# A change to a kernel

A Trainium2 kernel in raw Bass. Each change is traced through the code before it is run; then its result is given, and at the end why.

## The inputs

From the reference program:

~~~python
D_MODEL = 1024
BATCH = 1
SEQ = 1024
DEPTH = 2
A_HEADS = 4
A_QK_DIM = 64
A_V_DIM = 2 * A_QK_DIM
A_QK_COLS = A_HEADS * 2 * A_QK_DIM
A_WIDTH = A_HEADS * A_V_DIM
ROPE_THETA = 500000.0
ROPE_DIM = A_QK_DIM // 4
Q_BLOCK = 128
NEG_INF = -1e30
C_WIDTH = 512
CONV_WIDTH = 3
R_HEADS = 4
R_QK_DIM = 64
R_V_DIM = 2 * R_QK_DIM
R_QK_COLS = R_HEADS * R_QK_DIM
R_WIDTH = R_HEADS * R_V_DIM
R_CHUNK = 128
RET_THETA = 10000.0
N_BRANCH = 3
BRANCH_WIDTH = 512
EPS = 1e-6
SPLIT_SIZES = (A_QK_COLS, A_QK_COLS, A_WIDTH, A_WIDTH,
               C_WIDTH, C_WIDTH, C_WIDTH, C_WIDTH,
               R_QK_COLS, R_QK_COLS, R_WIDTH, R_WIDTH,
               N_BRANCH * D_MODEL)
IN_COLS = sum(SPLIT_SIZES)
D_MIX = D_MODEL
CONV_WIDTH_2 = D_MIX // 4
CONV_GROUPS = 4
CONV_K = 31
MLA_HEADS = 8
MLA_NOPE = 64
MLA_ROPE = 32
MLA_QK = MLA_NOPE + MLA_ROPE
MLA_V = 64
MLA_WIDTH = MLA_HEADS * MLA_V
Q_LORA = 768
KV_LORA = 256
ROPE_THETA_2 = 10000.0
SG_HEADS = 4
SG_CHUNK = 128
def setup_inputs(seed=0):
    out = dict(first_inputs(seed))
    for name, value in second_inputs(seed + 1).items():
        if name != "x":
            out[name + "_2"] = value
    return out
def setup_inputs(seed=0):
    import zlib
    import numpy as np
    out = dict(_drawn_inputs(seed))
    spreads = {}
    factors = {'attn_subln_g': 8.0,
     'final_norm_g': 3.452,
     'conv_b_2': 4.823,
     'conv_ln_g_2': 35.232,
     'conv_ln_b_2': 64.0,
     'conv_pw_b_2': 45.36,
     'q_norm_g_2': 4.593,
     'qk_q_g_2': 5.279,
     'qk_k_g_2': 4.459,
     'sg_ln_g_2': 64.0,
     'sg_ln_b_2': 200.0,
     'sg_b_2': 6.468,
     'branch_norm_g_2': 5.282}
    for name, (base, spread) in spreads.items():
        noise = np.random.default_rng([zlib.crc32(name.encode()), seed]).standard_normal(out[name].shape)
        drawn = base * np.exp(spread * noise) if base else spread * noise
        out[name] = __import__('jax').numpy.asarray(drawn.astype(out[name].dtype))
    for name, factor in factors.items():
        out[name] = (out[name] * factor).astype(out[name].dtype)
    return out
~~~

## The kernel

This version passes the check below. Parts that the changes do not touch are left out, as marked.

~~~python
from contextlib import ExitStack
import numpy as np
import concourse.bass as bass
from concourse import mybir
F32 = mybir.dt.float32
F32R = mybir.dt.float32r
BF16 = mybir.dt.bfloat16
ALU = mybir.AluOpType
ACT = mybir.ActivationFunctionType
AX_X = mybir.AxisListType.X
class Group:
    pass
P = 128
SEQ, D_MODEL, DEPTH = 1024, 1024, 2
KT = D_MODEL // P
NT = SEQ // P
HALF = SEQ // 2
EPS = 1e-6
NEG = -1e30
HEADS = 4
A_QK = 64
B1_TILES = 4
R_CHUNK = 128
M_HEADS, M_NOPE, M_ROPE, M_V = 8, 64, 32, 64
M_QK = M_NOPE + M_ROPE
# ... lines 26 to 39 stand in the diff
B2_PRELUDE = [("q", 0, 0, 0), ("kv", 0, 0, 0), ("st", 0, 0, 0), ("ks", 0, 0, 0), ("q", 0, 1, 0), ("vt", 0, 0, 0),
              ("kv", 0, 1, 0), ("st", 0, 1, 0), ("ks", 0, 1, 0), ("q", 0, 0, 1), ("vt", 0, 1, 0), ("kv", 0, 0, 1),
              ("st", 0, 0, 1)]
B2_STEPS = [([], [("ks", 0, 0, 1)]),
# ... lines 44 to 92 left out
    for kind, h, half in all_pieces(B1_PRELUDE, B1_SLOTS, HEADS):
        if (kind in ("q", "k", "v", "z") or kind in EARLY) and half == 0:
# ... lines 95 to 124 left out
    for kind, p, sd, half in all_pair_pieces():
        if kind in ("q", "kv"):
# ... lines 127 to 141 left out
def uses_of_block1():
    a = [("s", h, q, c) for h in range(HEADS) for q in range(NT) for c in (0, 1)]
    t = []
    a += [x[0] for x in merge_panels(0)]
    a += conv_panels()
# ... lines 147 to 155 stand in the diff
    a = []
    for c in (0, 1):
# ... lines 158 to 183 left out
class Ring:
    def __init__(self, name, uses, sem, buffers=2):
# ... lines 186 to 188 left out
        self.filled_sem = sem(f"{name}_filled")
        self.drained_sem = [sem(f"{name}{b}_drained") for b in range(buffers)]
    def buf(self, use):
        return self.at[use] % self.buffers
    def filled(self, L, use, j=0):
        return self.filled_sem, L * self.n + self.at[use] + 1 + 2 * j
    def drained(self, L, use, j=0):
        u = self.at[use]
        return self.drained_sem[u % self.buffers], L * self.per[u % self.buffers] + u // self.buffers + 1 + j
    def before(self, use):
        return self.at[use] >= self.buffers
    def room(self, L, use, j=0):
        u = self.at[use]
        return self.drained_sem[u % self.buffers], L * self.per[u % self.buffers] + u // self.buffers + j
    def freed(self, use):
        return self.drained_sem[self.at[use] % self.buffers]
# ... lines 205 to 207 left out
class Tally:
    def __init__(self, sem, per_layer, before=0):
        self.sem, self.per, self.before = sem, per_layer, before
    def upto(self, L, k):
        return self.sem, L * self.per + k + self.before
class Chain:
    def __init__(self, sem, base=0):
        self.sem, self.k = sem, base
    def step(self, eng, ins):
        ins.then_inc(self.sem, 1)
        self.k += 1
        eng.wait_ge(self.sem, self.k)
# ... lines 220 to 246 left out
    n = 100
class K:
# ... lines 249 to 263 stand in the diff
            return top.enter_context(nc.semaphore(name))
        def sb(name, shape, dt=F32):
            return top.enter_context(nc.sbuf_tensor(name, shape, dt))
        X = sb("X", [P, KT, SEQ])
        Hhi = sb("Hhi", [P, KT, SEQ], F32R)
# ... lines 269 to 276 left out
        rope = sb("rope", [P, 2, SEQ])
# ... lines 278 to 281 left out
        psA = top.enter_context(nc.psum_tensor("psA", [P, 2, SEQ], F32))
        psT = top.enter_context(nc.psum_tensor("psT", [P, 2, SEQ], F32))
        env = Group()
        env.nc, env.x, env.par1, env.lamv, env.finalg, env.ng = nc, x, par1, lamv, finalg, ng
        env.par2, env.pww, env.sgw, env.sgb, env.consts = par2, pww, sgw, sgb, consts
        env.ropes, env.out, env.xs, env.X, env.Hhi, env.Hlo = ropes, out, xs, X, Hhi, Hlo
        env.Whi, env.Wlo, env.ident, env.ones, env.identb = Whi, Wlo, ident, ones, identb
        env.maskb, env.rope, env.epsc, env.psA, env.psT, env.sem, env.gg = maskb, rope, epsc, psA, psT, sem, gg
# ... lines 290 to 292 left out
        env.out_filled, env.x_ready = Tally(sem("out_filled"), 2 * KT), Tally(sem("x_ready"), 2 * KT)
        env.saved = [Tally(sem(f"saved{half}"), 16) for half in (0, 1)]
        env.sq_done, env.sq_added = Tally(sem("sq_done"), 2 * KT), Tally(sem("sq_added"), 2 * (KT - 1))
        env.summed, env.rstd = Tally(sem("summed"), 2), Tally(sem("rstd"), 2)
        env.h_scaled, env.h_hi, env.h_lo = (Tally(sem(n), 2 * KT) for n in ("h_scaled", "h_hi", "h_lo"))
        env.par2_in = sem("par2_in")
# ... lines 299 to 303 left out
        def _(sp):
            for (w_dram, panels, the_runs, base), inputs in zip(parts, (inputs1, inputs2)):
                inputs(sp)
                NP = len(panels)
                with sp.Fori(0, DEPTH) as L:
                    for p0, pairs, sizes, off in the_runs:
                        with sp.Fori(0, pairs) as i:
                            for b in (0, 1):
                                sp.wait_ge(s.w_split, L * NP + p0 + b + 1 + base + i * 2)
# ... lines 313 to 316 left out
        def _(pool):
# ... lines 318 to 320 left out
            for w_dram, panels, the_runs, base in parts:
                NP = len(panels)
                with pool.Fori(0, DEPTH) as L:
                    for p0, pairs, sizes, off in the_runs:
                        with pool.Fori(0, pairs) as i:
                            for b in (0, 1):
# ... lines 327 to 331 left out
                                pool.wait_ge(s.w_hi, L * NP + p0 + b + 1 + base + i * 2)
# ... lines 333 to 348 left out
def three_pass_half(pe, dst, whi, wlo, rhi, rlo, nk, M, half, begun, arrived=None):
# ... lines 350 to 361 left out
def three_pass(pe, ps, whi, wlo, rhi, rlo, nk, M, begun, first=True, last=True, arrived=None,
               order=None, tile_read=None):
    dst = halves(ps, M)
    order = order or range(nk)
    for k in order:
# ... lines 367 to 369 left out
        for w, r, end in ((whi, rhi, False), (whi, rlo, False), (wlo, rhi, True)):
            for h in (0, 1):
                mm = pe.matmul(dst[h], w[:, cols], r[k][:, h * HALF:(h + 1) * HALF],
                               start=first and k == order[0] and r is rhi and w is whi,
# ... lines 374 to 376 left out
                    begun = None
# ... lines 378 to 383 stand in the diff
def cols(half):
# ... lines 385 to 387 left out
def first_block(env):
    nc, X, Hhi, Hlo, rope, ident, ones = env.nc, env.X, env.Hhi, env.Hlo, env.rope, env.ident, env.ones
    psA, psT, identb, maskb, epsc = env.psA, env.psT, env.identb, env.maskb, env.epsc
    SCALE = A_QK ** -0.5
    with ExitStack() as ctx:
        def sem(name):
            return env.sem("b1_" + name)
        def sb(name, shape, dt=F32):
            return ctx.enter_context(nc.sbuf_tensor("b1_" + name, shape, dt))
        Bhi = sb("Bhi", [P, B1_TILES, SEQ], F32R)
        Blo = sb("Blo", [P, B1_TILES, SEQ], F32R)
        wk = sb("wk", [P, 8, SEQ])
        upad = sb("upad", [P, SEQ + 2])
        rraw = sb("rraw", [P, 2, SEQ])
# ... lines 402 to 420 stand in the diff
        av, f = uses_of_attention(B1_PRELUDE, B1_SLOTS, HEADS)
        AV = Ring("b1AV", av, env.sem, 1)
        F = Ring("b1F", f, env.sem, 3)
# ... lines 424 to 427 left out
        NP = len(P1)
# ... lines 429 to 435 stand in the diff
            sem(n) for n in ("tok_rs", "y_ready", "y_turned", "x_turned", "x_copied"))
        rope_in = Tally(sem("rope_in"), 2 * 16)
        x_back = [Tally(sem(f"x_back{n}"), 2 * 16) for n in range(KT)]
        sq2_done, sq2_added, summed2, mean2, root2, both, x_fin = (
            sem(n) for n in ("sq2_done", "sq2_added", "summed2", "mean2", "root2", "both", "x_fin"))
        lam_sum, lam_exp = Tally(sem("lam_sum"), 1), Tally(sem("lam_exp"), 1)
        rotated = Tally(sem("rotated"), 4 * HEADS)
# ... lines 443 to 448 left out
        rk_scaled, r_rot = Tally(sem("rk_scaled"), HEADS // 2), Tally(sem("r_rot"), HEADS)
# ... lines 450 to 452 left out
        AQ, AK, AVAL, Z = [wk[:, 0], wk[:, 4]], [wk[:, 1], wk[:, 5]], [wk[:, 2], wk[:, 6]], wk[:, 3]
        RAW = wk[:, 7]
        HELD = {("cx", 0): wk[:, 0], ("cb", 0): wk[:, 1], ("cx", 1): wk[:, 2], ("cb", 1): wk[:, 7]}
        CX, CB = ([HELD.get((n, c), wk[:, t]) for c in range(B1_TILES)] for n, t in (("cx", 4), ("cb", 5)))
        CZ, CONV = wk[:, 6], wk[:, 3]
        GATES = (4, 0)
# ... lines 459 to 465 stand in the diff
        OUT, RSTD, ROOT2 = [psA[:, b, 0:HALF] for b in (0, 1)], psT[:, 1, HALF:], psT[:, 1, 0:HALF]
        SQ, SQ2, MEAN2, ROOT1 = (psT[:, 1, 0:HALF], psT[:, 0, 0:HALF]), psT[:, 0, HALF:], rraw[:, 0, 0:HALF], rraw[:, 0, HALF:]
        def scaled_tile(L, half, t):
# ... lines 469 to 476 stand in the diff
        ZE = rtab[:, K.zeta - K.dmask:K.decay - K.dmask].rearrange("p (h c) -> p h c", h=2)
        DEC = rtab[:, K.decay - K.dmask:]
# ... lines 479 to 486 left out
        def rotations(h, kind, half):
            done = [("q", 0), ("k", 0), ("q", 1), ("k", 1)] if h == 0 else [("q", 0), ("q", 1), ("k", 0), ("k", 1)]
            return 4 * h + done.index((kind, half)) + 1
        def head_rows(h):
            return slice((h % 2) * A_QK, (h % 2 + 1) * A_QK)
        def ring_of(use):
            return (A, psA) if use in A.at else (T, psT)
        def load_inputs(sp):
            sp.dma_start(ident[:], env.consts[:, K.ident:K.ident + P]).then_inc(consts_in, 16)
            for t in range(4):
# ... lines 497 to 503 stand in the diff
            if half:
# ... lines 505 to 515 left out
        env.last_sums = last_sums
        def tensor(pe):
            def panel(L, name, rhi, rlo, nk=KT, j=0, arrived=None):
                p = PAN1[name]
                pe.wait_ge(s.w_split, L * NP + p + 3 + j * 2)
                if A.before(name):
                    pe.wait_ge(*A.room(L, name, j))
                three_pass(pe, psA[:, A.buf(name)], env.Whi[:, p % 2], env.Wlo[:, p % 2],
                           [rhi[:, k] for k in range(nk)], [rlo[:, k] for k in range(nk)], nk, P, s.panel_begun)\
                    .then_inc(A.filled_sem, 1)
            def full(dst, lhsT, rhs, start=True, stop=True):
                for h in (0, 1):
                    c = slice(h * HALF, (h + 1) * HALF)
                    mm = pe.matmul(dst[:, c], lhsT, rhs[:, c], start=start, stop=stop)
                return mm
            def turn(dst, src, blocks):
# ... lines 532 to 542 stand in the diff
                    use = ("s", h, q, c)
                    if A.before(use):
                        pe.wait_ge(*A.room(L, use))
                if q == 0:
                    pe.wait_ge(*rotated.upto(L, 4 * h + 4))
# ... lines 548 to 553 left out
                for c in (0, 1):
                    dst = psA[:, A.buf(("s", h, q, c))]
                    pe.matmul(dst[:, q * P:n], identb[:], maskb[:], start=False, stop=True)\
                        .then_inc(A.filled_sem, 1)
            def piece(L, use):
# ... lines 559 to 564 left out
                kind, h, half = use
                c, psF = slice(half * HALF, (half + 1) * HALF), bank(use)
# ... lines 567 to 574 stand in the diff
                    pe.wait_ge(*F.room(L, use))
                if kind in ("q", "k", "v", "z") or kind in EARLY:
                    mm = three_pass_half(pe, psF, env.Whi[:, p % 2], env.Wlo[:, p % 2],
# ... lines 578 to 585 stand in the diff
                    pe.wait_ge(*a_sq.upto(L, 2 * h + half + 1))
                    mm = pe.matmul(psF, ones[:], TMP, start=True, stop=True)
                mm.then_inc(F.filled_sem, 1)
            def values(L, h, g):
                for use in F.last_of(("t", h, 4 * g + 3, g), ("vt", h, 1)):
                    pe.wait_ge(*F.drained(L, use))
                if AV.before((h, g)):
                    pe.wait_ge(*AV.room(L, (h, g)))
# ... lines 594 to 597 left out
                mm.then_inc(AV.filled_sem, 1)
            def attention(L):
                for use in B1_PRELUDE:
                    piece(L, use)
                    if L == 0 and use == ("q", 0, 0):
                        turn_normed((4, 5))
# ... lines 604 to 610 stand in the diff
                    pe.wait_ge(setup, 1)
                scores(L, 0, 0)
                for h in range(HEADS):
                    for q in range(NT):
                        if q + 1 < NT:
                            scores(L, h, q + 1)
# ... lines 617 to 625 left out
                        for use in turns(h, q):
                            k0 = 4 * use[-1]
                            pe.wait_ge(*F.room(L, use))
                            turn(bank(use), PR[q % 2][0][:, k0 * P:], min(4, q + 1 - k0)).then_inc(F.filled_sem, 1)
# ... lines 630 to 639 left out
            def turn_keys(L, pr):
                use = ("ks", pr)
                pe.wait_ge(*rk_scaled.upto(L, pr + 1))
                pe.wait_ge(*T.room(L, use))
                turn(psT[:, T.buf(use)], KZ, NT).then_inc(T.filled_sem, 1)
            def turn_values(L, h):
                use = ("rvt", h)
                pe.wait_ge(*A.drained(L, ("rv", h)))
                pe.wait_ge(*T.room(L, use))
                turn(psT[:, T.buf(use)], R_RAWV, NT).then_inc(T.filled_sem, 1)
            def chunk_scores(L, h):
                use, rows = ("rs", h), head_rows(h)
                ring, ps = ring_of(use)
                pe.wait_ge(*r_rot.upto(L, 2 * (h // 2) + 2))
                pe.wait_ge(*ring.room(L, use))
# ... lines 655 to 657 left out
                mm.then_inc(ring.filled_sem, 1)
            def chunk_states(L, h):
                use, rows = ("kv", h), head_rows(h)
                pe.wait_ge(*T.drained(L, ("rvt", h)))
                if h % 2 == 0:
                    pe.wait_ge(*T.drained(L, ("ks", h // 2)))
                pe.wait_ge(*T.room(L, use))
# ... lines 665 to 668 left out
                mm.then_inc(T.filled_sem, 1)
            def chunk_outputs(L, h):
                use, rows = ("ro", h), head_rows(h)
                ring, ps = ring_of(use)
                pe.wait_ge(*ring.room(L, use))
                pe.wait_ge(*ring_of(("rs", h))[0].drained(L, ("rs", h)))
                pe.wait_ge(*T.drained(L, ("kv", h)))
# ... lines 676 to 680 left out
                mm.then_inc(ring.filled_sem, 1)
            def head_squares(L, h):
                use = ("rss", h)
                pe.wait_ge(*r_sq.upto(L, h + 1))
                pe.wait_ge(*T.room(L, use))
                full(psT[:, T.buf(use)], ones[:], RSQ).then_inc(T.filled_sem, 1)
            def turn_normed(tiles):
                for t in tiles:
# ... lines 689 to 691 left out
                    turn(psA[:, t % 2], Y[t % 2], KT).then_inc(y_turned, 1)
            def turn_tokens(half):
                for t in range(4 * half, 4 * half + 4):
                    if t < 2:
                        pe.wait_ge(*h_lo.upto(0, 14 + 2 * t))
                    else:
                        pe.wait_ge(x_copied, t - 1)
                    turn(psA[:, t % 2], XT[t], KT).then_inc(x_turned, 1)
            pe.wait_ge(consts_in, 48)
            turn_normed(range(4))
            for L in range(DEPTH):
# ... lines 703 to 705 left out
                    panel(L, name, Hhi, Hlo)
                merge(L, 1)
# ... lines 708 to 716 stand in the diff
                chunk_scores(L, 0)
                chunk_states(L, 0)
# ... lines 719 to 722 left out
                panel(L, ("rz", 1), Hhi, Hlo)
                chunk_scores(L, 1)
# ... lines 725 to 735 stand in the diff
                chunk_scores(L, 2)
                chunk_states(L, 2)
# ... lines 738 to 772 left out
        def scalar(act):
            def root(L, use, dst, mean, done, cols=SEQ):
                act.wait_ge(*T.filled(L, use))
# ... lines 776 to 778 left out
                act.activation(dst, dst, ACT.Exp, scale=-0.5).then_inc(done, 1)
            def take(L, use, dst, func=ACT.Copy, j=0):
                act.wait_ge(*A.filled(L, use, j))
                act.activation(dst, psA[:, A.buf(use)], func).then_inc(A.freed(use), 1)
            def exps(L, h, q):
                act.wait_ge(*nmax.upto(L, h * NT + q + 1))
                n = (q + 1) * P
                for c in (0, 1):
                    use = ("s", h, q, c)
                    act.activation(PR[q % 2][c][:, 0:n], psA[:, A.buf(use), 0:n], ACT.Exp,
                                   bias=negmax[:, q % 2, c:c + 1], scale=SCALE,
                                   accum_out=rowsum[:, q % 2, c:c + 1]).then_inc(A.freed(use), 1)
# ... lines 791 to 800 stand in the diff
                        act.wait_ge(*a_out.upto(L, 2 * h - 1 + half))
                    act.activation(Z[:, c], psF, ACT.Silu).then_inc(F.freed(use), 1)
                    act.preload_act_table_set("natural_log_exp_and_others")
                elif kind in EARLY:
                    act.wait_ge(*F.filled(L, use))
                    act.activation(HELD[EARLY[kind]][:, c], psF, ACT.Copy).then_inc(F.freed(use), 1)
                elif kind == "ss":
                    n = 2 * h + half
                    act.wait_ge(*F.filled(L, use))
                    act.activation(TMP, psF, ACT.Ln, bias=epsc[:, 0:1], scale=1.0 / P).then_inc(F.freed(use), 1)
                    act.wait_ge(*F.drained(L, use))
                    act.activation(TMP, TMP, ACT.Exp, scale=-0.5).then_inc(a_rs.sem, 1)
            def split(L, h, half):
                c = slice(half * HALF, (half + 1) * HALF)
                act.wait_ge(*a_out.upto(L, 2 * h + half + 1))
                act.activation(Bhi[:, h, c], TMP, ACT.Copy).then_inc(b_hi.sem, 1)
            def values(L, h, g):
                act.wait_ge(*AV.filled(L, (h, g)))
# ... lines 819 to 821 left out
            def attention(L):
                for use in B1_PRELUDE:
                    piece(L, use)
                    if use == ("q", 0, 0):
                        if L == 0:
                            high_tokens(4)
                            high_tokens(5)
                            act.dma_start(par[:], env.par1.rearrange("l p c -> p l c")).then_inc(params_in, 16)
# ... lines 830 to 832 left out
                    elif use == ("k", 0, 0):
                        if L == 0:
# ... lines 835 to 841 stand in the diff
                                high(L, 1, t)
# ... lines 843 to 847 left out
                    act.wait_ge(*saved[half].upto(L, 16))
# ... lines 849 to 855 stand in the diff
                for h in range(HEADS):
                    for q in range(NT):
# ... lines 858 to 869 left out
                        for use in turns(h, q):
                            k0, k1 = 4 * use[-1], min(q + 1, 4 * use[-1] + 4)
                            act.wait_ge(*F.filled(L, use))
                            act.activation(WT[:, k0:k1, (q % 4) * P:(q % 4 + 1) * P],
                                           bank(use)[:, 0:(k1 - k0) * P].rearrange("p (k c) -> p k c", c=P),
                                           ACT.Copy).then_inc(F.freed(use), 1)
# ... lines 876 to 886 left out
            def gates(L, i):
                with act.Fori(0, KT // 2) as jj:
                    for b in (0, 1):
                        use = ("gate", i, b)
                        act.wait_ge(*A.drained(L, ("branch", i, 0), jj * 2 + b - 2))
                        act.wait_ge(*A.filled(L, use, jj * 2))
                        act.activation(wk[:, GATES[i] + b], psA[:, A.buf(use)], ACT.Sigmoid)\
                            .then_inc(A.freed(use), 1)
            def keys(L, pr):
                act.wait_ge(*T.filled(L, ("ks", pr)))
                act.activation(KS, psT[:, T.buf(("ks", pr))], ACT.Copy).then_inc(T.freed(("ks", pr)), 1)
            def head_norm(L, h):
# ... lines 899 to 901 left out
                act.wait_ge(*ring.filled(L, use))
# ... lines 903 to 905 left out
                root(L, ("rss", h), RSQ, 1.0 / P, r_rs.sem)
# ... lines 907 to 917 left out
            def copy_tokens(half):
# ... lines 919 to 921 left out
                act.wait_ge(x_copied, 4 * half + 4)
# ... lines 923 to 933 left out
            def high(L, half, t):
                act.wait_ge(*h_scaled.upto(L - 1, half * KT + t + 1))
                act.activation(Hhi[:, t, cols(half)], scaled_tile(L, half, t), ACT.Copy).then_inc(h_hi.sem, 1)
# ... lines 937 to 939 left out
            act.dma_start(GAIN, env.ng.partition_broadcast(P)).then_inc(gain_in, 16)
            for t in range(4, NT):
                act.dma_start(XT[t], x_tiles[t]).then_inc(x_in[t], 16)
# ... lines 943 to 951 left out
            act.dma_start(rope[:], env.ropes[0]).then_inc(rope_in.sem, 16)
            for L in range(DEPTH):
# ... lines 954 to 956 left out
                act.wait_ge(*rotated.upto(L, 4 * HEADS))
                act.dma_start(rope[:], env.ropes[1]).then_inc(rope_in.sem, 16)
                gates(L, 0)
                for c in range(B1_TILES):
# ... lines 961 to 965 left out
                    if c > 1:
                        take(L, ("cb", c), CB[c])
                    take(L, ("cz", c), CZ, ACT.Silu)
                    act.wait_ge(*c_out.upto(L, c + 1))
# ... lines 970 to 986 stand in the diff
                take(L, ("rv", 3), R_RAWV)
                head_norm(L, 2)
                take(L, ("rz", 3), Z, ACT.Silu)
                take(L, ("gate", 2, 0), wk[:, 0], ACT.Sigmoid)
# ... lines 991 to 993 left out
                for j in range(KT):
                    act.wait_ge(*merged.upto(L, KT + j + 1))
                    act.activation(Hhi[:, j], X[:, j], ACT.Copy).then_inc(m_hi.sem, 1)
# ... lines 997 to 999 left out
                if L + 1 < DEPTH:
                    act.dma_start(rope[:], env.ropes[0]).then_inc(rope_in.sem, 16)
# ... lines 1002 to 1026 left out
            act.wait_ge(x_fin, KT)
            act.dma_start(xs_v[:, :, cols(0)], X[:, :, cols(0)]).then_inc(saved[0].sem, 16)
# ... lines 1029 to 1040 stand in the diff
                for c in (0, 1):
                    use = ("s", h, q, c)
                    dve.wait_ge(*A.filled(L, use))
                    step(dve.reduce_max(rowmax[:, c:c + 1], psA[:, A.buf(use), 0:n], AX_X))
                dve.tensor_scalar(negmax[:, q % 2], rowmax[:], -SCALE, None, ALU.mult).then_inc(nmax.sem, 1)
            def mix(L, h, q):
# ... lines 1047 to 1050 left out
                step(dve.reciprocal(inv[:, q % 2], rowsum[:, q % 2]))
                step(dve.tensor_scalar(p1, p1, inv[:, q % 2, 1:2], lam[:, 4:5], ALU.mult, ALU.mult))
                dve.scalar_tensor_tensor(out=p0, in0=p0, scalar=inv[:, q % 2, 0:1], in1=p1, op0=ALU.mult, op1=ALU.add)\
                    .then_inc(mixed.sem, 1)
# ... lines 1055 to 1068 stand in the diff
                elif kind == "ss":
                    n = 2 * h + half
# ... lines 1071 to 1081 left out
            def attention(L):
                for use in B1_PRELUDE:
                    piece(L, use)
                if L == 0:
                    dve.wait_ge(params_in, 32)
# ... lines 1087 to 1093 left out
                for h in range(HEADS):
                    for q in range(NT):
# ... lines 1096 to 1102 left out
                        done, late = late, []
# ... lines 1104 to 1153 left out
            def states(L, h):
                rows = head_rows(h)
                use = ("kv", h)
                kv = psT[:, T.buf(use)]
                dve.wait_ge(*T.filled(L, use))
                step(dve.tensor_copy(ST[rows, P:2 * P], kv[rows, 0:P]))
                for n in range(1, NT - 1):
                    ins = dve.scalar_tensor_tensor(out=ST[rows, (n + 1) * P:(n + 2) * P],
# ... lines 1162 to 1182 left out
            def layer_params(L):
                step(dve.tensor_copy(cur[:], par[:, L]))
                raw = lamraw[:, L].rearrange("p (m two c) -> p m two c", m=2, two=2)
# ... lines 1186 to 1249 left out
            dve.memset(upad[:, 0:2], 0.0).then_inc(dve_step.sem, 1)
            dve.wait_ge(dve_step.sem, 2)
            dve.wait_ge(consts_in, 48)
# ... lines 1253 to 1265 left out
            for L in range(DEPTH):
# ... lines 1267 to 1276 left out
                for c in range(B1_TILES):
                    dve.wait_ge(*A.filled(L, ("cc", c)))
# ... lines 1279 to 1293 left out
                    dve.wait_ge(*b_hi.upto(L, 8 + c + 1))
                    dve.tensor_tensor(Blo[:, c], CONV, Bhi[:, c].bitcast(F32), ALU.subtract)\
# ... lines 1296 to 1304 stand in the diff
                states(L, 0)
                values(L, 1)
# ... lines 1307 to 1315 stand in the diff
                states(L, 2)
# ... lines 1317 to 1351 left out
        env.last_finished = last_finished
        return load_inputs, tensor, scalar, vector
def second_block(env):
    nc, X, Hhi, Hlo, rope, ident, ones = env.nc, env.X, env.Hhi, env.Hlo, env.rope, env.ident, env.ones
    psA, psT, identb, maskb, epsc = env.psA, env.psT, env.identb, env.maskb, env.epsc
    SCALE = M_QK ** -0.5
    with ExitStack() as ctx:
        def sem(name):
            return env.sem("b2_" + name)
        def sb(name, shape, dt=F32):
            return ctx.enter_context(nc.sbuf_tensor("b2_" + name, shape, dt))
        wk = sb("wk", [P, 18, SEQ])
# ... lines 1364 to 1375 left out
        swapm = sb("swapm", [P, 2 * M_ROPE])
        causal = sb("causal", [P, P])
        a_uses, t_uses = uses_of_block2()
        A = Ring("b2A", a_uses, env.sem)
        T = Ring("b2T", t_uses, env.sem)
        av, f = uses_of_pairs()
        AV = Ring("b2AV", av, env.sem, 1)
        F = Ring("b2F", f, env.sem, 3)
# ... lines 1384 to 1428 left out
        Q, PR = [wk[:, 4], wk[:, 5]], [wk[:, 10], wk[:, 11]]
# ... lines 1430 to 1447 left out
        def col(k):
# ... lines 1449 to 1457 left out
        env.norm2 = par[:, 0, C2.norm:C2.norm + KT]
# ... lines 1459 to 1465 left out
        env.load_params2 = load_params
# ... lines 1467 to 1473 left out
        def tensor(pe):
            def panel(L, name, nk=KT, M=P, j=0, tiles=None, dst=None, done=None, first=True, last=True, arrived=None,
# ... lines 1476 to 1478 left out
                if dst is None:
                    if A.before(name):
                        pe.wait_ge(*A.room(L, name, j))
                    dst, done = psA[:, A.buf(name)], A.filled_sem
# ... lines 1483 to 1488 left out
            def full(dst, lhsT, rhs, start=True, stop=True):
                for h in (0, 1):
                    c = slice(h * HALF, (h + 1) * HALF)
                    mm = pe.matmul(dst[:, c], lhsT, rhs[:, c], start=start, stop=stop)
                return mm
# ... lines 1494 to 1516 left out
            def piece(L, use):
# ... lines 1518 to 1521 left out
                c, psF = slice(half * HALF, (half + 1) * HALF), bank(use)
# ... lines 1523 to 1532 left out
                else:
                    source = ("q" if kind == "st" else "kv", p, sd, half)
# ... lines 1535 to 1628 left out
            for L in range(DEPTH):
# ... lines 1630 to 1682 left out
                panel(L, ("kr", 1), KT // 2, P, tiles=range(KT // 2, KT), dst=psT[:, T.buf("kr")],
                      done=T.filled_sem, first=False)
# ... lines 1685 to 1715 left out
        def scalar(act):
# ... lines 1717 to 1723 left out
            def take(L, use, dst, func=ACT.Copy):
                act.wait_ge(*A.filled(L, use))
                act.activation(dst, psA[:, A.buf(use)], func).then_inc(A.freed(use), 1)
# ... lines 1727 to 1729 left out
            def latent(L, j):
# ... lines 1731 to 1733 left out
                first = j in (0, Q_LORA_T)
# ... lines 1735 to 1744 left out
            def piece(L, use):
                kind, p, sd, half = use
                c, psF = slice(half * HALF, (half + 1) * HALF), bank(use)
# ... lines 1748 to 1946 left out
        def vector(dve):
            def step(ins):
                dve_step.step(dve, ins)
# ... lines 1950 to 1966 left out
            def taps(L, t, k0, k1):
# ... lines 1968 to 1971 left out
                for k in range(max(k0, 1), k1):
                    ins = dve.scalar_tensor_tensor(out=YC[:, t], in0=ypad[:, t, k:k + SEQ],
# ... lines 1974 to 1996 left out
            def piece(L, use):
                kind, p, sd, half = use
                c, u, psF = slice(half * HALF, (half + 1) * HALF), half_at(p, sd, half), bank(use)
# ... lines 2000 to 2204 left out
def _tiles(v, n):
    return np.ascontiguousarray(v.reshape(n, P).T)
# ... lines 2207 to 2212 stand in the diff
    out = []
    for name, nk, m in P1:
        if name[0] == "branch":
            w = w_branch[name[1]][:, name[2] * P:(name[2] + 1) * P]
        elif name[0] == "out":
            w = w_out[:, name[1] * P:(name[1] + 1) * P]
# ... lines 2219 to 2224 stand in the diff
    starts = dict(zip(("a", "g", "zc", "cq", "ckv", "kr", "zm", "u", "v", "zs"),
                      np.cumsum([0, 256, 256, 256, 768, 256, 32, 512, 256, 256]).tolist()))
# ... lines 2227 to 2245 left out
    return np.concatenate(out, axis=1)
def _tables():
    f = np.float32
    t = np.zeros((P, K.n), f)
    idx = np.arange(P)
# ... lines 2251 to 2261 stand in the diff
    log_g = np.log(f(1.0) - f(2.0) ** (f(-5.0) - np.arange(HEADS, dtype=f))).astype(f)
    diff = (idx[None, :] - idx[:, None]).astype(f)
    scale = f(A_QK ** -0.5)
# ... lines 2265 to 2274 left out
    inv_a = f(500000.0) ** (-np.arange(0, 16, 2, dtype=f) / f(16))
    inv_r = f(1.0) / (f(10000.0) ** np.linspace(0.0, 1.0, 32, dtype=f))
    inv_m = f(10000.0) ** (-np.arange(16, dtype=f) / f(16))
# ... lines 2278 to 2284 stand in the diff
    ropes[2, M_QK:] = ropes[2, M_NOPE:M_QK, ::-1]
    return t, ropes
def _params1(norm_g, attn_subln_g, conv_w):
    out = np.zeros((DEPTH, P, C1.n), np.float32)
# ... lines 2289 to 2304 left out
        for col, v in ((C2.conv_b, conv_b), (C2.cln_g, cln_g), (C2.cln_b, cln_b), (C2.pwb, pwb),
                       (C2.sln_g, sln_g), (C2.sln_b, sln_b)):
# ... lines 2307 to 2315 left out
def kernel(x, norm_g, w_in, attn_lambda, attn_subln_g, conv_w, w_branch, w_out, final_norm_g, norm_g_2,
# ... lines 2317 to 2323 left out
    consts, ropes = _tables()
# ... lines 2325 to 2349 left out
~~~

## The check

Each version is built for the chip and then run in the instruction-level simulator with its race detector on. The run must end, and the outputs must be finite and agree with the reference within bounds. A version can fail by a data race, a semaphore race, a deadlock, NaN or inf, wrong values, a read of memory that it has not written, or a refusal by the build. The simulator fills memory that was never written with NaN and refuses most reads of bytes that still belong to an earlier tile.

## Change 1, to the kernel above

~~~diff
--- before.py
+++ after.py
@@ -26,14 +26,13 @@
 Q_LORA_T, KV_LORA_T = 6, 2
 CONV_K = 31
 PAD = CONV_K - 1
-B1_PRELUDE = [("q", 0, 0), ("k", 0, 0), ("sq", 0, 0), ("sk", 0, 0), ("q", 0, 1), ("k", 0, 1), ("sq", 0, 1),
-              ("sk", 0, 1), ("v", 0, 0), ("v", 0, 1)]
+B1_PRELUDE = [("q", 0, 0), ("k", 0, 0), ("q", 0, 1), ("k", 0, 1), ("v", 0, 0), ("v", 0, 1)]
 B1_SLOTS = [([("vt", 0, 0)], [("q", 1, 0), ("x0", 0, 0, True)]),
             ([("vt", 0, 1)], [("q", 1, 1), ("x0", 0, 1, True)]),
-            ([("sq", 1, 0)], [("k", 1, 0), ("b0", 0, 0, True), ("ss", -1, 1)]),
-            ([], [("sq", 1, 1), ("k", 1, 1), ("b0", 0, 1, True)]),
-            ([("sk", 1, 0)], [("z", 0, 0)]),
-            ([("sk", 1, 1)], [("z", 0, 1)]),
+            ([], [("k", 1, 0), ("b0", 0, 0, True), ("ss", -1, 1)]),
+            ([], [("k", 1, 1), ("b0", 0, 1, True)]),
+            ([], [("z", 0, 0)]),
+            ([], [("z", 0, 1)]),
             ([("v", 1, 0), ("x1", 0, 0, True)], [("ss", 0, 0), ("x1", 0, 1, True)]),
             ([("b1", 0, 0, True)], [("v", 1, 1), ("b1", 0, 1, True)])]
 EARLY = {"x0": ("cx", 0), "b0": ("cb", 0), "x1": ("cx", 1), "b1": ("cb", 1)}
@@ -147,9 +146,8 @@
     a += [x[0] for x in merge_panels(1)]
     a += [("rq", 0), ("rk", 0), ("rv", 0), ("rz", 0), ("rs", 0), ("rv", 1), ("ro", 0), ("rz", 1), ("rs", 1),
           ("rq", 1), ("ro", 1), ("rk", 1), ("rv", 2), ("rz", 2), ("rs", 2), ("rv", 3), ("ro", 2), ("rz", 3)]
-    t += [("swaprq", 0), ("swaprk", 0), ("ks", 0), ("rvt", 0), ("kv", 0), ("rvt", 1), ("rss", 0), ("kv", 1),
-          ("swaprq", 1), ("rss", 1), ("swaprk", 1), ("ks", 1), ("rvt", 2), ("kv", 2), ("rvt", 3), ("rss", 2),
-          ("rs", 3), ("kv", 3), ("ro", 3), ("rss", 3)]
+    t += [("ks", 0), ("rvt", 0), ("kv", 0), ("rvt", 1), ("rss", 0), ("kv", 1), ("rss", 1), ("ks", 1), ("rvt", 2),
+          ("kv", 2), ("rvt", 3), ("rss", 2), ("rs", 3), ("kv", 3), ("ro", 3), ("rss", 3)]
     a += [x[0] for x in merge_panels(2)]
     return a, t
 def uses_of_block2():
@@ -249,15 +247,13 @@
     ident = 0
     ones = 128
     mask = 256
-    swapa = 384
-    swapr = 512
-    swapm = 640
-    causal = 768
-    dmask = 896
-    xi = 896 + 512
-    zeta = 896 + 768
-    decay = 896 + 1024
-    n = 896 + 1024 + 2
+    swapm = 384
+    causal = 512
+    dmask = 640
+    xi = 640 + 512
+    zeta = 640 + 768
+    decay = 640 + 1024
+    n = 640 + 1024 + 2
 def build(nc, x, w1, par1, lamv, finalg, w2, par2, pww, sgw, sgb, consts, ropes, ng, out, xs):
     with ExitStack() as top:
         def sem(name):
@@ -378,6 +374,8 @@
         if tile_read is not None and k != order[-1]:
             mm.then_inc(tile_read, 1)
     return mm
+def exchange(half):
+    return [i ^ half if i < 2 * half else i for i in range(32)]
 OUTS = [(half, j) for half in (0, 1) for j in range(KT)]
 NORM_AT = {10: (0, 1), 11: (2, 3), 12: (4, 5), 13: (6, 7)}
 NORM_AT2 = {9: (0,), 10: (1,), 11: (2,), 12: (3,), 13: (4,), 14: (5,), 15: (6, 7)}
@@ -402,19 +400,17 @@
         par = sb("par", [P, DEPTH, C1.n])
         cur = sb("cur", [P, C1.n])
         fing = sb("fing", [P, KT])
-        lamraw = sb("lamraw", [P, DEPTH, 4 * A_QK])
         lamt = sb("lamt", [P, 2 * A_QK])
         lam = sb("lam", [P, 6])
         gcol = sb("gcol", [P, 1])
-        swapa = sb("swapa", [P, P])
-        swapr = sb("swapr", [P, P])
         rtab = sb("rtab", [P, K.n - K.dmask])
         rowmax = sb("rowmax", [P, 2])
         negmax = sb("negmax", [P, 2, 2])
         rowsum = sb("rowsum", [P, 2, 2])
         inv = sb("inv", [P, 2, 2])
         tok = sb("tok", [P, 2, NT])
-        first = sb("first", [P, SEQ])
+        first = sb("first", [P, 2, SEQ])
+        lamraw = first[:, 0, 0:DEPTH * 4 * A_QK].rearrange("p (l c) -> p l c", l=DEPTH)
         a_uses, t_uses = uses_of_block1()
         A = Ring("b1A", a_uses, env.sem)
         T = Ring("b1T", t_uses, env.sem)
@@ -429,7 +425,7 @@
         s, saved = env.s, env.saved
         out_filled, x_ready, sq_done, sq_added = env.out_filled, env.x_ready, env.sq_done, env.sq_added
         summed, rstd, h_scaled, h_hi, h_lo = env.summed, env.rstd, env.h_scaled, env.h_hi, env.h_lo
-        consts_in, params_in, swapa_in, rtab_in = (sem(n) for n in ("consts_in", "params_in", "swapa_in", "rtab_in"))
+        consts_in, params_in, rtab_in = (sem(n) for n in ("consts_in", "params_in", "rtab_in"))
         x_in = [sem(f"x_in{t}") for t in range(NT)]
         gain_in, setup, tok_step = sem("gain_in"), sem("setup"), Chain(sem("tok_step"))
         tok_rs, y_ready, y_turned, x_turned, x_copied = (
@@ -459,7 +455,7 @@
         WT = X[:, 0:4].rearrange("p a b -> p (a b)").rearrange("p (k q) -> p k q", k=NT)
         PR = [[X[:, 4], X[:, 5]], [X[:, 6], X[:, 7]]]
         TMP, ROT = upad[:, 2:2 + HALF], upad[:, 2 + HALF:]
-        XT = [first[:], upad[:, 2:]] + [wk[:, t] for t in range(2, NT)]
+        XT = [first[:, 0], first[:, 1]] + [wk[:, t] for t in range(2, NT)]
         Y, JUNK = [rtab[:, 0:D_MODEL], rraw[:, 0]], psT[:, 1]
         GAIN, MASK = rraw[:, 1], lamt[:]
         SQSUM, SQSUM2, BACK = wk[:, 7], upad[:, 2:], [wk[:, 3 + n // 2, cols(n % 2)] for n in range(KT)]
@@ -469,8 +465,8 @@
             if L == DEPTH and half:
                 return psT[:, 0, cols(t % 2)]
             return psA[:, t % 2, HALF:]
-        Q, KK, V, R_ROT = wk[:, 0], wk[:, 1], wk[:, 2], wk[:, 7]
-        RSQ, R_RAWQ, R_RAWK, R_RAWV = upad[:, 2:], rraw[:, 0], wk[:, 5], rraw[:, 1]
+        Q, KK, V = wk[:, 0], wk[:, 1], wk[:, 2]
+        RSQ, R_ROT, R_RAWV = upad[:, 2:], rraw[:, 0], rraw[:, 1]
         KZ, SM, KS, ST, QX = wk[:, 4], wk[:, 4], wk[:, 5], wk[:, 6], wk[:, 7]
         DM = rtab[:, 0:HEADS * P].rearrange("p (h c) -> p h c", h=HEADS)
         XI = rtab[:, K.xi - K.dmask:K.zeta - K.dmask].rearrange("p (h c) -> p h c", h=2)
@@ -497,7 +493,6 @@
                 sp.dma_start(XT[t], x_tiles[t]).then_inc(x_in[t], 16)
             for k, dst in ((K.ones, ones[:]), (K.mask, MASK)):
                 sp.dma_start(dst, env.consts[:, k:k + P]).then_inc(consts_in, 16)
-            sp.dma_start(swapa[:], env.consts[:, K.swapa:K.swapa + P]).then_inc(swapa_in, 16)
         env.r_rot, env.x_fin = r_rot, x_fin
         def last_sums(pe, half):
             pe.wait_ge(*sq_added.upto(DEPTH - 1, (KT - 1) * (half + 1)))
@@ -532,11 +527,6 @@
                 for i in range(blocks):
                     mm = pe.transpose(dst[:, i * P:(i + 1) * P], src[:, i * P:(i + 1) * P], ident[:])
                 return mm
-            def swap(L, use, raw, mat, raw_tile):
-                pe.wait_ge(*A.drained(L, raw))
-                if T.before(use):
-                    pe.wait_ge(*T.room(L, use))
-                full(psT[:, T.buf(use)], mat[:], raw_tile).then_inc(T.filled_sem, 1)
             def scores(L, h, q):
                 n = (q + 1) * P
                 for c in (0, 1):
@@ -567,8 +557,8 @@
                 if kind in ("q", "k", "v", "z") or kind in EARLY:
                     p = PAN1[panel_of(kind, h)]
                     pe.wait_ge(s.w_split, L * NP + p + 3)
-                if kind in ("sq", "sk", "vt"):
-                    source = ({"sq": "q", "sk": "k", "vt": "v"}[kind], h, half)
+                if kind == "vt":
+                    source = ("v", h, half)
                     if F.buf(source) != F.buf(use):
                         pe.wait_ge(*F.drained(L, source))
                 if F.before(use):
@@ -578,8 +568,6 @@
                                          [Hhi[:, k] for k in range(KT)], [Hlo[:, k] for k in range(KT)], KT, P,
                                          half, s.panel_begun if half == (kind == "k" and h == 0) else None,
                                          arrived if kind == "q" and h == 0 else None)
-                elif kind in ("sq", "sk"):
-                    mm = pe.matmul(psF, swapa[:], (AQ if kind == "sq" else AK)[h % 2][:, c], start=True, stop=True)
                 elif kind == "vt":
                     mm = turn(psF, RAW[:, c], NT // 2)
                 else:
@@ -604,7 +592,6 @@
                     elif L == 0 and use == ("k", 0, 0):
                         turn_normed((6, 7))
                         turn_tokens(0)
-                        pe.wait_ge(swapa_in, 16)
                     elif L == 0 and use == ("q", 0, 1):
                         turn_tokens(1)
                 if L == 0:
@@ -708,9 +695,6 @@
                 panel(L, ("rq", 0), Hhi, Hlo)
                 panel(L, ("rk", 0), Hhi, Hlo)
                 panel(L, ("rv", 0), Hhi, Hlo)
-                pe.wait_ge(rtab_in, 48)
-                swap(L, ("swaprq", 0), ("rq", 0), swapr, R_RAWQ)
-                swap(L, ("swaprk", 0), ("rk", 0), swapr, R_RAWK)
                 panel(L, ("rz", 0), Hhi, Hlo)
                 turn_keys(L, 0)
                 turn_values(L, 0)
@@ -725,11 +709,9 @@
                 chunk_states(L, 1)
                 panel(L, ("rq", 1), Hhi, Hlo)
                 chunk_outputs(L, 1)
-                swap(L, ("swaprq", 1), ("rq", 1), swapr, R_RAWQ)
                 head_squares(L, 1)
                 panel(L, ("rk", 1), Hhi, Hlo)
                 panel(L, ("rv", 2), Hhi, Hlo)
-                swap(L, ("swaprk", 1), ("rk", 1), swapr, R_RAWK)
                 panel(L, ("rz", 2), Hhi, Hlo)
                 turn_keys(L, 1)
                 turn_values(L, 2)
@@ -791,10 +773,9 @@
             def piece(L, use):
                 kind, h, half = use
                 c, psF = slice(half * HALF, (half + 1) * HALF), bank(use)
-                if kind in ("q", "k", "v"):
+                if kind == "v":
                     act.wait_ge(*F.filled(L, use))
-                    dst = {"q": AQ[h % 2], "k": AK[h % 2], "v": RAW}[kind]
-                    act.activation(dst[:, c], psF, ACT.Copy).then_inc(F.freed(use), 1)
+                    act.activation(RAW[:, c], psF, ACT.Copy).then_inc(F.freed(use), 1)
                 elif kind == "z":
                     act.wait_ge(*F.filled(L, use))
                     if h:
@@ -835,7 +816,7 @@
                             high_tokens(6)
                             high_tokens(7)
                             copy_tokens(0)
-                            act.dma_start(lamraw[:], env.lamv.rearrange("l c -> (l c)").partition_broadcast(P)
+                            act.dma_start(lamraw, env.lamv.rearrange("l c -> (l c)").partition_broadcast(P)
                                           .rearrange("p (l c) -> p l c", l=DEPTH)).then_inc(params_in, 16)
                         else:
                             for t in range(4, KT):
@@ -849,7 +830,6 @@
                 exps(L, 0, 0)
                 if L == 0:
                     act.dma_start(rtab[:], env.consts[:, K.dmask:K.n]).then_inc(rtab_in, 16)
-                    act.dma_start(swapr[:], env.consts[:, K.swapr:K.swapr + P]).then_inc(rtab_in, 16)
                     act.dma_start(fing[:], env.finalg).then_inc(rtab_in, 16)
                     env.load_params2(act)
                 late = []
@@ -970,17 +950,13 @@
                     act.activation(Bhi[:, c], CONV, ACT.Copy).then_inc(b_hi.sem, 1)
                 gates(L, 1)
                 act.wait_ge(*merged.upto(L, KT))
-                take(L, ("rq", 0), R_RAWQ)
-                take(L, ("rk", 0), R_RAWK)
                 take(L, ("rv", 0), R_RAWV)
                 take(L, ("rz", 0), Z, ACT.Silu)
                 keys(L, 0)
                 take(L, ("rv", 1), R_RAWV)
                 head_norm(L, 0)
                 take(L, ("rz", 1), Z, ACT.Silu)
-                take(L, ("rq", 1), R_RAWQ)
                 head_norm(L, 1)
-                take(L, ("rk", 1), R_RAWK)
                 take(L, ("rv", 2), R_RAWV)
                 take(L, ("rz", 2), Z, ACT.Silu)
                 keys(L, 1)
@@ -1029,12 +1005,15 @@
         def vector(dve):
             def step(ins):
                 dve_step.step(dve, ins)
-            def rotate(L, use, raw, raw_tile, dst, done):
-                dve.wait_ge(*A.drained(L, raw))
-                step(dve.tensor_tensor(dst, raw_tile, rope[:, 0], ALU.mult))
-                dve.wait_ge(*T.filled(L, use))
-                dve.tensor_tensor(R_ROT, psT[:, T.buf(use)], rope[:, 1], ALU.mult).then_inc(T.freed(use), 1)
-                dve.wait_ge(*T.drained(L, use))
+            def rotate(L, use, dst, done):
+                raw = psA[:, A.buf(use)]
+                dve.wait_ge(*A.filled(L, use))
+                if use[0] == "rk":
+                    dve.wait_ge(*r_rot.upto(L, 2 * use[1] + 1))
+                step(dve.stream_shuffle(R_ROT, raw, exchange(16)))
+                dve.tensor_tensor(dst, raw, rope[:, 0], ALU.mult).then_inc(A.freed(use), 1)
+                step(dve.tensor_tensor(R_ROT, R_ROT, rope[:, 1], ALU.mult))
+                dve.wait_ge(*A.drained(L, use))
                 dve.tensor_tensor(dst, dst, R_ROT, ALU.add).then_inc(done, 1)
             def maxima(L, h, q):
                 n = (q + 1) * P
@@ -1055,14 +1034,15 @@
             def piece(L, use):
                 kind, h, half = use
                 c, psF = slice(half * HALF, (half + 1) * HALF), bank(use)
-                if kind in ("sq", "sk"):
-                    dst = (AQ if kind == "sq" else AK)[h % 2][:, c]
+                if kind in ("q", "k"):
+                    dst = (AQ if kind == "q" else AK)[h % 2][:, c]
                     dve.wait_ge(*F.filled(L, use))
-                    dve.tensor_tensor(ROT, psF, rope[:, 1, c], ALU.mult).then_inc(F.freed(use), 1)
-                    step(dve.tensor_tensor(dst, dst, rope[:, 0, c], ALU.mult))
+                    step(dve.stream_shuffle(ROT, psF, exchange(8)))
+                    dve.tensor_tensor(dst, psF, rope[:, 0, c], ALU.mult).then_inc(F.freed(use), 1)
+                    step(dve.tensor_tensor(ROT, ROT, rope[:, 1, c], ALU.mult))
                     dve.wait_ge(*F.drained(L, use))
                     dve.tensor_tensor(dst, dst, ROT, ALU.add).then_inc(rotated.sem, 1)
-                    dve.wait_ge(*rotated.upto(L, rotations(h, kind[1], half)))
+                    dve.wait_ge(*rotated.upto(L, rotations(h, kind, half)))
                 elif kind == "vt":
                     dve.wait_ge(*F.filled(L, use))
                     dve.tensor_copy(AVAL[h % 2][:, c], psF).then_inc(F.freed(use), 1)
@@ -1296,9 +1276,9 @@
                         .then_inc(b_lo.sem, 1)
                 merge(L, 1)
                 dve.wait_ge(*rope_in.upto(L, 32))
-                rotate(L, ("swaprq", 0), ("rq", 0), R_RAWQ, Q, r_rot.sem)
-                rotate(L, ("swaprk", 0), ("rk", 0), R_RAWK, KK, r_rot.sem)
-                dve.wait_ge(rtab_in, 48)
+                rotate(L, ("rq", 0), Q, r_rot.sem)
+                rotate(L, ("rk", 0), KK, r_rot.sem)
+                dve.wait_ge(rtab_in, 32)
                 decayed(L, 0)
                 values(L, 0)
                 masked(L, 0)
@@ -1307,9 +1287,9 @@
                 head_tail(L, 0)
                 masked(L, 1)
                 states(L, 1)
-                rotate(L, ("swaprq", 1), ("rq", 1), R_RAWQ, Q, r_rot.sem)
+                rotate(L, ("rq", 1), Q, r_rot.sem)
                 head_tail(L, 1)
-                rotate(L, ("swaprk", 1), ("rk", 1), R_RAWK, KK, r_rot.sem)
+                rotate(L, ("rk", 1), KK, r_rot.sem)
                 decayed(L, 1)
                 values(L, 2)
                 masked(L, 2)
@@ -2207,6 +2187,7 @@
 def _panel(w, nk):
     m = w.shape[1]
     return w.reshape(nk, P, m).transpose(1, 0, 2).reshape(P, nk * m)
+PAIRED = np.r_[0:16, 32:48, 16:32, 48:64]
 def _pack1(w_in, w_branch, w_out):
     starts = dict(zip(("aq", "ak", "av", "az", "cx", "cb", "cc", "cz", "rq", "rk", "rv", "rz", "gate"),
                       np.cumsum([0, 512, 512, 512, 512, 512, 512, 512, 512, 256, 256, 512, 512]).tolist()))
@@ -2219,6 +2200,8 @@
         else:
             c = starts[name[0]] + (name[1] * D_MODEL + name[2] * P if name[0] == "gate" else name[1] * P)
             w = w_in[:, c:c + P]
+            if name[0] in ("rq", "rk"):
+                w = w[:, np.r_[PAIRED, A_QK + PAIRED]]
         out.append(_panel(w, nk))
     return np.concatenate(out, axis=1)
 def _pack2(w_in, w_uq, w_ukv, w_out):
@@ -2251,11 +2234,6 @@
     t[:, K.ident:K.ident + P] = np.eye(P)
     t[:, K.ones:K.ones + P] = 1
     t[:, K.mask:K.mask + P] = np.where(idx[None, :] <= idx[:, None], 0.0, NEG)
-    for col, size, half in ((K.swapa, 64, 8), (K.swapr, 64, 32)):
-        for m in range(P):
-            r = m % size
-            if r < 2 * half:
-                t[m - r + (r + half) % (2 * half), col + m] = 1
     for r in range(M_ROPE):
         t[M_NOPE + (r + 16) % 32, [K.swapm + r, K.swapm + M_ROPE + r]] = 1
     t[:, K.causal:K.causal + P] = idx[:, None] <= idx[None, :]
@@ -2278,7 +2256,7 @@
     for n, inv, half, size, base in ((0, inv_a, 8, 64, 0), (1, inv_r, 32, 64, 0), (2, inv_m, 16, 128, 64)):
         ang = (pos[None, :] * inv[:, None].astype(f)).astype(f)
         for m in range(P):
-            r = (m - base) % size
+            r = PAIRED[m % size] if n == 1 else (m - base) % size
             if m >= base and r < 2 * half:
                 ropes[n, m, 0] = np.cos(ang[r % half])
                 ropes[n, m, 1] = np.sin(ang[r % half]) * (-1 if r < half else 1)
~~~

### Trace

1. Hunks in order.
 - `B1_PRELUDE`/`B1_SLOTS`: the `sq`, `sk` pieces go, so the F ring (3 buffers) is renumbered.
 - `uses_of_block1`: four `swap*` uses leave the T ring, 20 to 16.
 - `K`: `swapa`, `swapr` go and offsets fall by 256.
 - `exchange(half)`: a 32-entry index list.
 - Buffers: `first` doubles, `lamraw` becomes a view of `first[:, 0]`, `swapa`, `swapr` go, `XT[1]` moves to `first[:, 1]`, `R_ROT` moves from `wk[:, 7]` to `rraw[:, 0]`, `R_RAWQ`, `R_RAWK` go.
 - Loads, PE: swap DMAs, swap matmuls and their waits go.
 - ACT: copies of q, k, rq, rk go.
 - DVE: `rotate` and `piece` read PSUM and use `stream_shuffle`; `rtab_in` 48 becomes 32.
 - Host: `PAIRED` reorders rq, rk columns and `ropes[1]`.

2. Is the shuffle the right permutation? `exchange(8)` gives i^8 for i below 16, identity above. In a 64-row head, rows 0–15 exchange 0↔8, as `swapa` did. Rows 32–47 are exchanged too, but the printed loop fills sine only for r<16, so finite values there meet whatever the table starts with; its initialisation is left out. `exchange(16)` swaps 0–15 with 16–31 in each quadrant. `PAIRED` puts original 0–15, 32–47 in the first quadrant and 16–31, 48–63 in the second, so position 0 (r=0) meets position 16 (r=32) and position 63 (r=63) meets position 47 (r=31). `r = PAIRED[m % size]` gives angle r%32 and negative sign for r<32. That agrees at both ends and in the middle.

3. Does anything else see the reordered features? Scores contract q and k under one order. States take rows from the same k order and outputs contract them with q. Decay depends on head and token, not feature. `A_QK + PAIRED` keeps each head in its own 64 columns. The order cancels.

4. Is the new operand legal? The Trainium skill's VectorE page gives STREAM_SHUFFLE as a 32-way permute with a rate listed for PSUM operands, and VectorE may read fp32 PSUM. Each instruction has one PSUM tensor input; `dst = raw * rope` pairs one PSUM with one SBUF. All start at partition 0. The builder's argument form is not printed, a small residual.

5. Attention piece. `step(stream_shuffle(ROT, psF))` completes, `dst = psF*cos` increments `F.freed`, `step(ROT *= sin)` completes, then `wait F.drained` covers dst before the add. The piece ends by waiting `rotated`, so the next shuffle cannot overwrite ROT under the add. `rotations` for head 0 is q0,k0,q1,k1 = 1,2,3,4, the new prelude order; for later heads q0,q1,k0,k1, the slot order. `scores` waits 4h+4.

6. Can the F ring lock in the prelude? Uses: q00 buffer 0, k00 buffer 1, q01 buffer 2, k01 buffer 0 again. PE issues `turn_normed((4, 5))`, `turn_normed((6, 7))`, `turn_tokens(0)` and, after q01, `turn_tokens(1)`, all before the first fill that needs a drain, k01. So even a DVE stream that does its token work before `attention` can reach q00. ACT's hooks on `("q", 0, 0)` and `("k", 0, 0)` still fire with their pieces empty.

7. ROT is now written in DVE's q00 piece, which may come before `turn_tokens(0)` reads `XT[1]`. The old `XT[1]` was `upad[:, 2:]`, containing ROT; the move to `first[:, 1]` separates them. The load and the transpose both go through the `XT` list, so the writer follows the name.

8. `lamraw` overlays `XT[0]`. Its DMA follows `copy_tokens(0)`, which holds `act.wait_ge(x_copied, 4 * half + 4)`, that is 4. `x_copied` 4 means tile 0 was transposed and copied, hence PE has read `XT[0]`; normalisation of tile 0 preceded `turn_normed`. 512 columns hold DEPTH×256. Layer 1 reads it again, and no printed line rewrites `first`.

9. Writes into `AQ`, `AK` move from ACT to DVE. `AQ[0]` for head 2 is written after its F fill, which PE issues after head 0's scores; the TensorE page says matmuls complete in program order. `wk[:, 4]` and `wk[:, 5]` as `XT[4]`, `XT[5]` were read by `turn_tokens(1)` before q(1,0). Closed.

10. Retention rotation. rq0 is filled in A; the shuffle, two multiplies and `wait A.drained` precede the add. rk waits `r_rot` 2·0+1=1, or 3 for pair 1, before reusing `R_ROT`. PE: rv0 needs rq0 drained, rz0 needs rk0 drained, both by DVE, whose `rotate` calls need only fills and rope. For pair 1, PE's rk1 needs rq1 drained, and DVE rotates rq1 before `head_tail(L, 1)`; rv2 needs ro1, drained in `head_tail(L, 1)`. No cycle shows. Q's old readers on PE, the scores of heads 0 and 1, are ahead of rq1's matmul.

11. Which wait left with the ACT copies? ACT took rq after `merged.upto(L, KT)`, so the old `A.drained(raw)` carried that order. Now DVE writes `R_ROT`, Q and KK after `merge(L, 1)` with no `merged` wait. Gates of merge 1 sit in `wk[:, 0]` and `wk[:, 1]`; PE's rq0 follows panels that needed earlier branches drained, and rk0 needs the last predecessor drained, so those reads are finished. Whether the merge keeps a product in `rraw[:, 0]` until its last add is in left-out lines; no printed line shows that.

12. T ring: PE order ks0, rvt0, kv0, rvt1, rss0, kv1, rss1, ks1, rvt2 matches the list, two buffers. `room` for the first use of layer 1 is 8 drains per buffer (16/2). For layer 0 it is 0, satisfied. Final `rss` moves from index 19 to 15, the same buffer.

13. `rtab_in`: two DMAs remain, 32, the number waited. `consts` offsets are symbolic; `rtab` keeps 1026 columns. SBUF change per partition: +4096 for `first`, −2048 `lamraw`, −1024 swaps, net +1024 bytes; the total cannot be formed.

14. Nothing printed fails. The riskiest new access is the shuffle's write of `R_ROT` after the merge; its reuse by the rk rotations is closed by `r_rot.upto(L, 2 * use[1] + 1)`, its first use only by unprinted lines. The forecast is a pass, with a data race there as the main remainder.

Verdict before the run: it passes the check (chance of passing: 75 in 100).

### Result

The version failed with a data race.

~~~text
PsumBankConflict: PSUM bank conflict (core 0): PE WRITE(psA) and the earlier Activation READ(psA) both use PSUM bank 0, partitions 0-31, and nothing orders them: the earlier instruction is Activation instruction #48 and engine PE is only synchronized with Activation instructions through #47.
Prior Instruction I-16807 : ACT Activation wait:S[b1_x_turned]>=7 out=[dt.float32@X_set+768:[[8192, 128], [1024, 8], [1, 128]]] in=[dt.float32@psA_set:[[2048, 128], [1, 1024]], 0, 1, 0] func=ActivationFunctionType.Copy  update:S[b1_x_copied]++1
Current Instruction I-1350 :  PE Matmult wait:S[b1_rotated]>=4 out=[dt.float32@psA_set:[[2048, 128], [1, 128]]] in=[dt.float32@b1_wk_set+1024:[[8192, 64], [1, 128]], dt.float32@b1_wk_set:[[8192, 64], [1, 128]]] start_tensor_calc=True stop_tensor_calc=False tile_size=(64, 128) tile_position=(0, 0) 
~~~

## Trying a fix

PE's I-1350 is the first matmul of `scores(L, 0, 0)`; it waits `b1_rotated` >= 4 and writes bank 0 of `psA`. ACT's I-16807 waits `b1_x_turned` >= 7, so it copies token tile 6 out of `psA[:, 0]`. In `turn_tokens(1)` PE's last wait, before tile 7, is `x_copied` >= 6: it covers tiles 0 to 5. The first scores use of each A buffer has no `room` wait. Formerly ACT's prelude copies of q and k freed F slots that PE awaited, which likely ordered the token copies too; the change to `if kind == "v":` in ACT's `piece` hands those copies to DVE, and `rotated` now does not prove ACT's last token copies. PE must see all eight token copies before scores. One wait after the layer-0 prelude covers tile 7 in `psA[:, 1]` as well.

~~~diff
--- before.py
+++ after.py
@@ -596,4 +596,5 @@
                         turn_tokens(1)
                 if L == 0:
+                    pe.wait_ge(x_copied, NT)
                     pe.wait_ge(setup, 1)
                 scores(L, 0, 0)
~~~

`x_copied` reaches 8 only after tiles 6 and 7 are read, so both `psA` buffers are free before the first scores. PE has by then issued every transpose and prelude fill, and ACT needs no scores to copy tokens, so no cycle appears. No space is added. The remaining risk is a second lost order that this stop hid, such as the earlier write of `ROT` in layer 1 or the first `R_ROT` after the merge. A pass is likelier than not. Chance of passing: 72 in 100.

The patched version passed the check.

The pass confirms that the wait orders the token copies before the first scores; it was not run on a chip. It cures the fault and keeps the change whole. Tile 7's need was not tested alone. The forecast's "ACT needs no scores to copy tokens" guessed at the unprinted place of `copy_tokens(1)`; the completed run bears it out. No other place to mend shows.

## Why change 1 failed

The rule that decides comes from the message and the Trainium skill's PSUM page: two engines on one bank and quadrant must be ordered. That page measured collisions and wrong reads when such accesses overlap, so a chip is exposed; not run.

Before the change the protection was a chain. PE's `sk` matmul for head 0, half 1 used another F buffer than `k`, so it waited for the drain of ACT's copy of k. `rotated` at 4 carried the same ACT progress, likely past the token copies; the place of `copy_tokens(1)` is not printed.

The trace in hindsight. Step 6 held the evidence and passed over it: "ACT's hooks on `("q", 0, 0)` and `("k", 0, 0)` still fire with their pieces empty." It tested the F ring for a lock and did not ask whether the token copies out of `psA` were still ordered before the scores. Step 11 asked "Which wait left with the ACT copies?" but only for rq and rk, not for q and k.

Step 5 checked the count `4h+4` for `scores` without asking which engines it now vouches for. The printed lines sufficed to raise the doubt: `turn(psA[:, t % 2], XT[t], KT)` uses the banks of the A ring, and nothing printed between it and the first scores waits for the last copies.

Step 14's "Nothing printed fails" and its forecast of a pass were wrong. Its main remainder, `R_ROT` after the merge, was the wrong place: those lines stand in the patched version, where the check raised nothing. The recounts in steps 12 and 13 hold.

To carry over. When a change moves PSUM evacuation from one engine to another or drops intermediate matmuls, list what each surviving semaphore still implies about the old engine, above all before the first use of a ring that has no room wait and takes over banks from start-up code.
